# A change to a kernel

A Trainium2 kernel in Tile for eight cores. Each change is traced through the code before it is run; then its result is given, and at the end why.

## The inputs

From the reference program:

~~~python
D_MODEL = 1024
BATCH = 1
SEQ = 1024
DEPTH = 2
CTX_LEN = 256
GRID_W = 64
GMLP_HEADS = 4
GMLP_HEAD_DIM = 64
GMLP_CHUNK = 128
W_A = GMLP_HEADS * GMLP_HEAD_DIM
DIFF_HEADS = 4
DIFF_HEAD_DIM = 64
DIFF_V_DIM = 2 * DIFF_HEAD_DIM
W_B = DIFF_HEADS * DIFF_V_DIM
CONV_GROUPS = 4
CONV_GROUP_DIM = 64
CONV_WIDTH = 3
W_C = CONV_GROUPS * CONV_GROUP_DIM
D_MIX = W_A + W_B + W_C
D_IN = 3 * W_A + 4 * W_B + 4 * W_C
KV_START = 3 * W_A + W_B
KV_END = KV_START + 2 * W_B
Q_BLOCK = 128
ROPE_BASE = 10000.0
ROPE_PAIRS = DIFF_HEAD_DIM // 4
EPS = 1e-6
kernel_name = "hybrid_parallel_heads_dit_trunk"
_drawn_inputs = setup_float32
def setup_float32(seed: int = 0) -> dict:
    key = jax.random.key(0)
    ks = jax.random.split(key, 24)
    f32 = jnp.float32
    nrm = lambda k, shape, s: jax.random.normal(k, shape, f32) * s
    return {
        "x": nrm(ks[0], (BATCH, SEQ, D_MODEL), 1.0),
        "c": nrm(ks[1], (BATCH, D_MODEL), 1.0),
        "ctx": nrm(ks[2], (BATCH, CTX_LEN, D_MODEL), 1.0),
        "c_ctx": nrm(ks[3], (D_MODEL,), 1.0),
        "w_mod": nrm(ks[4], (DEPTH, D_MODEL, 3 * D_MODEL), 0.5 * D_MODEL ** -0.5),
        "b_mod": nrm(ks[5], (DEPTH, 3 * D_MODEL), 0.02),
        "norm_g": 1.0 + nrm(ks[6], (DEPTH, D_MODEL), 0.02),
        "w_in": nrm(ks[7], (DEPTH, D_MODEL, D_IN), D_MODEL ** -0.5),
        "w_out": nrm(ks[8], (DEPTH, D_MIX, D_MODEL), D_MIX ** -0.5),
        "sgu_norm_g": 1.0 + nrm(ks[9], (DEPTH, W_A), 0.02),
        "sgu_w": nrm(ks[10], (DEPTH, GMLP_HEADS, GMLP_CHUNK, GMLP_CHUNK), GMLP_CHUNK ** -0.5),
        "sgu_b": 1.0 + nrm(ks[11], (DEPTH, GMLP_HEADS, GMLP_CHUNK), 0.02),
        "lambda_q1": nrm(ks[12], (DEPTH, DIFF_HEAD_DIM), 0.1),
        "lambda_k1": nrm(ks[13], (DEPTH, DIFF_HEAD_DIM), 0.1),
        "lambda_q2": nrm(ks[14], (DEPTH, DIFF_HEAD_DIM), 0.1),
        "lambda_k2": nrm(ks[15], (DEPTH, DIFF_HEAD_DIM), 0.1),
        "subln_g": 1.0 + nrm(ks[16], (DEPTH, DIFF_V_DIM), 0.02),
        "conv_w": nrm(ks[17], (DEPTH, CONV_WIDTH, W_C), CONV_WIDTH ** -0.5),
        "conv_b": nrm(ks[18], (DEPTH, W_C), 0.02),
        "final_g": 1.0 + nrm(ks[19], (D_MODEL,), 0.02),
    }
def setup_float32(seed=0):
    import zlib
    import numpy as np
    out = dict(_drawn_inputs(seed))
    spreads = {}
    factors = {'ctx': 2.97,
     'norm_g': 6.203,
     'sgu_norm_g': 64.0,
     'sgu_b': 64.0,
     'lambda_q1': 7.455,
     'lambda_k1': 5.764,
     'lambda_q2': 6.372,
     'lambda_k2': 8.0,
     'subln_g': 64.0,
     'conv_b': 63.278,
     'final_g': 8.046}
    for name, (base, spread) in spreads.items():
        noise = np.random.default_rng([zlib.crc32(name.encode()), seed]).standard_normal(out[name].shape)
        drawn = base * np.exp(spread * noise) if base else spread * noise
        out[name] = __import__('jax').numpy.asarray(drawn.astype(out[name].dtype))
    for name, factor in factors.items():
        out[name] = (out[name] * factor).astype(out[name].dtype)
    return out
def setup_inputs():
    return {k: jnp.asarray(v).astype(jnp.bfloat16) for k, v in setup_float32(0).items()}
~~~

## The kernel

This version passes the check below. Parts that the changes do not touch are left out, as marked.

~~~python
import math
import numpy as np
import concourse.bass as bass
import concourse.tile as tile
from concourse import mybir
from concourse.libnrt import PhysicalAddress, get_dma_mask_from_physical, logical_to_physical_core_id
F32 = mybir.dt.float32
BF16 = mybir.dt.bfloat16
ACTF = mybir.ActivationFunctionType
ALU = mybir.AluOpType
AX = mybir.AxisListType
P = 128
NC = 8
D = 1024
KT = 8
TL = 128
TC = 32
T = TL + TC
DEPTH = 2
EPS = 1e-6
WINDOW = 3
WBUFS = 8
ALL8 = ("core_a", "core_b", "hbm")
GROUPS = [list(range(NC))]
COL_Q, COL_K, COL_V = 768, 1280, 1792
COL_U, COL_AV, COL_AZ = 0, 256, 512
COL_BZ, COL_CB, COL_CC, COL_CX, COL_CZ = 2304, 2816, 3072, 3328, 3584
KV_K, KV_V, KV_VC, KV_N = 0, 640, 1152, 1280
def input_shard_spec():
    return {
        "x": (None, ALL8, None),
        "ctx": (None, ALL8, None),
        "w_mod": (None, None, ALL8),
        "b_mod": (None, ALL8),
    }
def _rope_table():
    inv = 10000.0 ** (-np.arange(16, dtype=np.float32) / 16.0)
    tab = np.zeros((NC, P, 2, TL), np.float32)
    tok = np.arange(NC * TL)
    row, col = (tok // 64).astype(np.float32), (tok % 64).astype(np.float32)
    for d in range(P):
        dd = d % 64
        axis, half, pair = dd // 32, (dd % 32) // 16, dd % 16
        ang = ((row if axis == 0 else col) * inv[pair]).astype(np.float32)
        tab[:, d, 0, :] = np.cos(ang).reshape(NC, TL)
        tab[:, d, 1, :] = (np.sin(ang) * (-1.0 if half == 0 else 1.0)).reshape(NC, TL)
    return tab
SHUF = [(i + 16) % 32 for i in range(32)]
def kernel(tc, ins, outs):
    with (
        tc.sbuf_pool(name="const", bufs=1) as cp,
        tc.sbuf_pool(name="wts", bufs=1) as wp,
        tc.sbuf_pool(name="work", bufs=1) as sp,
        tc.psum_pool(name="psS", bufs=2) as psS,
        tc.psum_pool(name="psW", bufs=2) as psW,
        tc.manual_schedule(),
    ):
        _body(tc, ins, outs, cp, wp, sp, psS, psW)
def _sel_table():
    sel = np.zeros((DEPTH * 4, DEPTH, 2, P), np.float32)
    for l in range(DEPTH):
        for ct in range(2):
            for hh in range(2):
                sel[l * 4 + 2 * ct + hh, l, ct, hh * 64 : hh * 64 + 64] = 1.0
    return sel.reshape(DEPTH * 4, DEPTH * 2 * P).astype(mybir.dt.np(BF16))
def _body(tc, ins, outs, cp, wp, sp, psS, psW):
# ... lines 67 to 72 left out
    halo_d = [nc.dram_tensor(f"halo_d{l}", [NC + 2, 4, 256], F32) for l in range(DEPTH)]
    gate_d = nc.dram_tensor("gate_d", [16, P], F32)
    vnc_d = nc.dram_tensor("vnc_d", [NC * TC, 256], BF16)
    def wbank(dt=F32):
        return psW.tile([P, 512 if dt == F32 else 1024], dt, name="wb", tag="w")
    def stile(name, dt=F32):
        return psS.tile([P, 1536 if dt == F32 else 3072], dt, name=name, tag="S")
    def rsqrt16(eng, y, x):
        shp = list(x.shape)
        n = int(np.prod(shp[1:]))
        t = sp.tile([P, n], F32, name="nwt", tag="nwt%d" % n, bufs=2)
        t = t[0 : shp[0], :]
        eng.tensor_scalar(y.bitcast(I32), x.bitcast(I32), -0.5, float(0x5F3759DF), ALU.mult, ALU.add)
        for c in (3.0, 12.0):
            if n == 1:
                eng.tensor_scalar(t, y, x, y, ALU.mult, ALU.mult)
                eng.tensor_scalar(y, t, -c, y, ALU.add, ALU.mult)
            else:
                eng.tensor_tensor(t, y, y, ALU.mult)
                eng.tensor_tensor(t, t, x, ALU.mult)
                if eng is pool:
                    eng.tensor_scalar(t, t, -c, None, ALU.add)
                    eng.tensor_tensor(y, t, y, ALU.mult)
                else:
                    eng.scalar_tensor_tensor(y, t, -c, y, ALU.add, ALU.mult)
    def rsqrt1(eng, y, x):
        rsqrt16(eng, y, x)
        eng.tensor_scalar(y, y, 1.0 / 16, None, ALU.mult)
    stream = []
    win = [WINDOW]
    gate_on = []
    def after(i, j):
        tc.add_manual_dep(
            i.ins, j.ins.name,
            mybir.DependencyInfo(mybir.DependencyClass.Sync, mybir.DependencyReason.DATA),
            reason="weight stream order",
        )
    def wdma(dst, src):
        i = sync.dma_start(out=dst, in_=src)
        w = win[0]
        if len(stream) >= w:
            after(i, stream[-w])
        if gate_on:
            after(i, gate_on.pop())
        stream.append(i)
    def warm(n, w=512):
        pw_ = wbank()
        for _ in range(n):
            pe.matmul(pw_[:, 0:w], ones[:], warmsrc[:, 0:w], start=True, stop=True)
    qz = cp.tile([P, 2, 4, T], BF16, name="qz")
    wt = {}
    def load_w(l, name, c0, n=512, into=None, off=0, mid=None):
        if name == "cz":
            t = wp.tile([P, KT, 256], BF16, name=f"w_{name}{l}", tag="wcz")
        elif into is None:
            t = wp.tile([P, KT, 512], BF16, name=f"w_{name}{l}", tag="wbig", bufs=WBUFS)
# ... lines 129 to 138 left out
    def load_wmod(l):
        t = wp.tile([P, KT, 384], BF16, name=f"wmod{l}", tag="wmod")
        for a in range(2):
            wdma(t[:, 4 * a : 4 * a + 4, :], ins["w_mod"][l, a * 512 : a * 512 + 512, :].rearrange("(k p) c -> p k c", p=P))
        return t
    def load_wout(l):
        t = wp.tile([P, KT, D], BF16, name=f"wout{l}", tag="wout")
        for a in range(4):
            wdma(t[:, 2 * a : 2 * a + 2, :], ins["w_out"][l, a * 256 : a * 256 + 256, :].rearrange("(k p) c -> p k c", p=P))
        wt[(l, "out")] = t
    cvec = cp.tile([16, P], BF16, name="cvec")
# ... lines 150 to 152 left out
    xin = sp.tile([P, D], BF16, name="xin")
    act.dma_start(out=xin[:], in_=ins["x"][0])
    cin = sp.tile([TC, D], BF16, name="cin")
    act.dma_start(out=cin[:], in_=ins["ctx"][0])
    vec1 = cp.tile([22, P], BF16, name="vec1")
    identf = cp.tile([P, P], F32, name="identf")
# ... lines 159 to 165 left out
    ident = cp.tile([P, P], BF16, name="ident")
    ones = cp.tile([P, P], BF16, name="ones")
    onesf = cp.tile([P, P], F32, name="onesf")
    epst = cp.tile([P, 1], F32, name="epst")
    junk = cp.tile([P, 1], F32, name="junk")
    zt = cp.tile([4, 256], F32, name="zt")
    lrhs = cp.tile([P, 2, DEPTH], F32, name="lrhs")
    dve.memset(ones[:], 1.0)
    warmsrc = cp.tile([P, 512], BF16, name="warmsrc")
# ... lines 175 to 182 left out
    modrow = [cp.tile([6, P], F32, name=f"modrow{l}") for l in range(DEPTH)]
    modall = [cp.tile([48, P], F32, name=f"modall{l}") for l in range(DEPTH)]
    mc0 = tc.collective(replica_groups=GROUPS, shared_outs=[modall[0][:]], sems=1)
    mcc = mc0.__enter__()
    vec2 = cp.tile([34, P], BF16, name="vec2")
# ... lines 188 to 191 left out
    for i, n in enumerate(["lambda_q1", "lambda_k1", "lambda_q2", "lambda_k2"]):
        pool.dma_start(out=vec2[30 + i : 31 + i, :], in_=ins[n][:, :].rearrange("l d -> (l d)").unsqueeze(0))
    pool.dma_start(out=vec2[0:8, :], in_=ins["final_g"][:].rearrange("(k p) -> k p", p=P))
    pv = wbank(BF16)
    pe.transpose(pv[:, 0:16], cvec[:], ident[0:16, 0:16])
    cs = cp.tile([P, 16], F32, name="cs")
    dve.tensor_copy(cs[:], pv[:, 0:16])
    ce = cp.tile([P, 16], F32, name="ce")
    act.activation(ce[:], cs[:], ACTF.Exp, scale=-1.0)
    dve.tensor_scalar(ce[:], ce[:], 1.0, None, ALU.add)
    dve.reciprocal(ce[:], ce[:])
    silc = cp.tile([P, 2, KT], BF16, name="silc")
    dve.tensor_tensor(silc[:].rearrange("p a k -> p (a k)"), ce[:], cs[:], ALU.mult)
    act.activation(junk[:], epst[:], ACTF.Sqrt)
    V1 = cp.tile([P, 22], F32, name="V1")
    V2 = cp.tile([P, 34], F32, name="V2")
    modT = [cp.tile([P, 24, 2], F32, name=f"modT{l}") for l in range(DEPTH)]
    amul = [cp.tile([P, KT, 2], F32, name=f"amul{l}") for l in range(DEPTH)]
    def mod_mm(l):
        pm = wbank()
        for j in range(3):
            for k in range(KT):
                pe.matmul(
                    pm[:, 2 * j : 2 * j + 2], wmod[l][:, k, j * P : (j + 1) * P], silc[:, :, k],
                    start=(k == 0), stop=(k == KT - 1),
                )
        return pm
    def mod_rows(l, pm):
        mod_c(l, pm)
        return mod_t(l)
    mcs = {}
    def mod_c(l, pm):
        mc = mcs[l] = cp.tile([P, 3, 2], F32, name=f"mc{l}")
        dve.tensor_tensor(
            mc[:], pm[:, 0:6].rearrange("p (j c) -> p j c", c=2),
            V1[:, 16 + 3 * l : 19 + 3 * l].unsqueeze(2).to_broadcast([P, 3, 2]), ALU.add,
        )
    def mod_t(l):
        mc = mcs[l]
        pr = wbank()
        pe.transpose(pr[0:6, 0:P], mc[:].rearrange("p j c -> p (j c)"), identf[:])
        return dve.tensor_copy(modrow[l][:], pr[0:6, 0:P])
    def mod_finish(l):
        pm = wbank()
        pe.transpose(pm[:, 0:48], modall[l][:], identf[0:48, 0:48])
        dve.tensor_copy(modT[l][:].rearrange("p t c -> p (t c)"), pm[:, 0:48])
        dve.scalar_tensor_tensor(
            amul[l][:], modT[l][:, 8:16, :], 1.0, V1[:, l * 8 : l * 8 + 8].unsqueeze(2).to_broadcast([P, KT, 2]),
            ALU.add, ALU.mult,
        )
    xT = sp.tile([P, KT, T], F32, name="xT")
# ... lines 243 to 252 left out
    sq = sp.tile([P, KT, T], BF16, name="sq")
    sd = sp.tile([P, T], F32, name="sd")
    rstd = sp.tile([P, T], F32, name="rstd")
    xr = sp.tile([P, KT, T], F32, name="xr")
# ... lines 257 to 262 left out
    def ssq_to_rstd(n):
        pss = wbank()
        for k in range(KT):
            pe.matmul(pss[:, 0:n], ones[:], sq[:, k, 0:n], start=(k == 0), stop=(k == KT - 1))
        act.activation(sd[:, 0:n], pss[:, 0:n], ACTF.Sqrt, bias=epst[:], scale=1.0 / D)
        dve.reciprocal(rstd[:, 0:n], sd[:, 0:n])
    load_w(0, "k", COL_K)
    mcc.remote_dma_broadcast_einops(modall[0][:], modrow[0][:], remote_sem=mcc.sems[0], repeat="R c f -> S (R c) f")
    mcc.wait_inc(mcc.sems[0], 16, acquire=[modall[0][:]])
    mc0.__exit__(None, None, None)
    ssq_to_rstd(T)
    warm(4)
    dve.tensor_tensor(xr[:, :, TL:T], xc_, rstd[:, TL:T].unsqueeze(1).to_broadcast([P, KT, TC]), ALU.mult)
    for k in range(KT):
        dve.tensor_tensor(xr[:, k, 0:TL], xl[:, k, :], rstd[:, 0:TL], ALU.mult)
# ... lines 278 to 280 left out
    hcw = cp.tile([P, 20], F32, name="hcw")
    sub = cp.tile([P, DEPTH], F32, name="sub")
    nlam = cp.tile([P, DEPTH], F32, name="nlam")
    def setup_vectors(pv2):
        dve.tensor_copy(V2[:], pv2[:, 0:34])
        dve.tensor_scalar(hcw[:], V2[:, 8:28], 0.5, None, ALU.mult)
        for l in range(DEPTH):
            dve.tensor_scalar(
# ... lines 289 to 296 left out
    def setup_lambda():
        pl = wbank()
        pe.matmul(pl[:, 0:4], onesf[:], lrhs[:].rearrange("p a l -> p (a l)"), start=True, stop=True)
        lex = cp.tile([P, 2 * DEPTH], F32, name="lex")
        act.activation(lex[:], pl[:, 0:4], ACTF.Exp)
        dve.tensor_tensor(nlam[:], lex[:, DEPTH : 2 * DEPTH], lex[:, 0:DEPTH], ALU.subtract)
        for l in range(DEPTH):
            dve.tensor_scalar(nlam[:, l : l + 1], nlam[:, l : l + 1], -lam_init[l], None, ALU.add)
    gate_on.append(mrow)
    load_w(0, "v", COL_V)
    ropet = cp.tile([P, 2, TL], F32, name="ropet")
# ... lines 308 to 310 left out
    wsr = cp.tile([P, DEPTH * 4, P], BF16, name="wsr")
    wsc = cp.tile([TC, 4, P], BF16, name="wsc")
    poff = (pid_s % 4) * TC
    sgub = cp.tile([8, P], BF16, name="sgub")
    sgubc = cp.tile([4, TC], BF16, name="sgubc")
    selb = cp.tile([8, DEPTH * 2 * P], BF16, name="selb")
# ... lines 317 to 330 left out
    def load_rest():
        wmod[1] = load_wmod(1)
        for l in range(DEPTH):
            sync.dma_start(out=halo_d[l][0], in_=zt[:])
            sync.dma_start(out=halo_d[l][NC + 1], in_=zt[:])
    wsT = cp.tile([P, DEPTH * 4, P], BF16, name="wsT")
    wscT = cp.tile([P, 4, TC], BF16, name="wscT")
    bsb = cp.tile([P, DEPTH * 2, P], BF16, name="bsb")
    bsc = cp.tile([P, 2, TC], BF16, name="bsc")
    def setup_sgu(ps):
# ... lines 341 to 347 left out
        for i in range(4):
            pe.matmul(ps[:, i * P : (i + 1) * P], selb[:, i * P : (i + 1) * P], sgub[:], start=True, stop=True)
        for ct in range(2):
            pe.matmul(ps[:, 768 + ct * TC : 768 + (ct + 1) * TC], selb[0:4, ct * P : (ct + 1) * P], sgubc[:], start=True, stop=True)
        return pv2
    def setup_sgu_out(ps):
        pw, pw2 = ps[:, 1024:1536].bitcast(BF16), ps[:, 512:768].bitcast(BF16)
        act.copy(wsT[:].rearrange("p i q -> p (i q)"), pw)
        act.copy(wscT[:].rearrange("p i q -> p (i q)"), pw2[:, 0 : 4 * TC])
        act.mul(bsb[:].rearrange("p i q -> p (i q)"), ps[:, 0:512], 0.5)
        act.mul(bsc[:].rearrange("p i q -> p (i q)"), ps[:, 768 : 768 + 2 * TC], 0.5)
    for l in range(DEPTH):
        upd = l < DEPTH - 1
        TT = T if upd else TL
        h = sp.tile([P, KT, T], BF16, name="h")
# ... lines 363 to 367 left out
        hc = sp.tile([P, KT, TC], F32, name="hc")
        cb_ = lambda ap: ap.to_broadcast([P, KT, TC])
        if l > 0:
            pool.tensor_tensor(hc[:], xT[:, :, TL:T], cb_(amul[l][:, :, 1:2]), ALU.mult)
            pool.tensor_tensor(hc[:], hc[:], cb_(rstd[:, TL:T].unsqueeze(1)), ALU.mult)
        else:
            pool.tensor_tensor(hc[:], xr[:, :, TL:T], cb_(amul[l][:, :, 1:2]), ALU.mult)
        pool.tensor_tensor(h[:, :, TL:T], hc[:], cb_(modT[l][:, 0:8, 1:2]), ALU.add)
        dh = (0, 3, 6) if l > 0 else (4, 5, 6, 7)
        def h_dve(k):
            dve.tensor_scalar(
                h[:, k, 0:TL], xr[:, k, 0:TL], amul[l][:, k, 0:1], modT[l][:, k, 0:1], ALU.mult, ALU.add
            )
        for k in range(KT):
# ... lines 382 to 391 left out
        if l > 0:
            xg = wp.tile([P, 2, D], F32, name="xg", tag="wbig", bufs=WBUFS)
# ... lines 394 to 396 left out
            fg = sp.tile([P, D], BF16, name="fg", tag="sq")
        kkl = sp.tile([P, NC, 640], BF16, name=f"kkg{l}", tag="kkg")
        vvl = sp.tile([P, NC, 640], BF16, name=f"vvg{l}", tag="vvg")
        shared = [kkl[:], vvl[:], halo_d[l][1 : NC + 1]]
        if upd:
            shared += [vnc_d[:, :]]
        coll = tc.collective(replica_groups=GROUPS, shared_outs=shared, sems=4 if upd else 3)
        cc = coll.__enter__()
        def proj(dst, w, ntok=T, tok0=0):
            for c in range(w.shape[2] // P):
                for k in range(KT):
                    pe.matmul(
                        dst(c), w[:, k, c * P : (c + 1) * P], h[:, k, tok0 : tok0 + ntok],
                        start=(k == 0), stop=(k == KT - 1),
                    )
        def pair(ps, n):
            return lambda c: ps[:, (c // 2) * 512 + (c % 2) * T : (c // 2) * 512 + (c % 2) * T + n]
        def v3(ps, o):
            return ps[:, o : o + 2 * T].rearrange("p (c t) -> p c t", t=T)
        kks = sp.tile([P, 640], BF16, name="kks")
        kvs = sp.tile([P, 640], BF16, name="kvs")
        def rope(ps, dst, scale, eng):
            ksh = sp.tile([P, 2, TL], F32, name="ksh", bufs=2)
            dve.stream_shuffle(ksh[:], ps[:, :, 0:TL], SHUF)
            t1 = sp.tile([P, 2, TL], F32, name="t1", bufs=2)
            dve.scalar_tensor_tensor(
                t1[:], ps[:, :, 0:TL], scale, ropet[:, 0:1, :].to_broadcast([P, 2, TL]), ALU.mult, ALU.mult
            )
            t2 = sp.tile([P, 2, TL], F32, name="t2", bufs=2)
            dve.scalar_tensor_tensor(
                t2[:], ksh[:], scale, ropet[:, 1:2, :].to_broadcast([P, 2, TL]), ALU.mult, ALU.mult
            )
            if eng is dve:
                eng.tensor_tensor(dst[:, :, 0:TL], t1[:], t2[:], ALU.add)
            else:
                for m in range(2):
                    r_ = slice(m * 64, m * 64 + 64)
                    eng.tensor_tensor(qz[r_, m, dst, 0:TL], t1[r_], t2[r_], ALU.add)
        ks = kks[:].rearrange("p (h t) -> p h t", t=T)
        pk = [wbank(), wbank()]
# ... lines 437 to 452 left out
        def send_k():
            cc.remote_dma_broadcast_einops(kkl[:], kks[:], remote_sem=cc.sems[0], repeat="R p f -> S p R f")
        if not upd:
            send_k()
# ... lines 457 to 465 left out
        def send_v():
            cc.remote_dma_broadcast_einops(vvl[:], kvs[:], remote_sem=cc.sems[-1], repeat="R p f -> S p R f")
        if True:
            if not upd:
# ... lines 470 to 492 left out
            vn = sp.tile([P, 256], BF16, name="vn")
            gss = sp.tile([P, 2], F32, name="gss")
            gsq = sp.tile([P, 256], BF16, name="gsq")
            vnc = sp.tile([TC, 256], BF16, name="vnc")
            gv = sp.tile([P, 2, 256], F32, name="gv")
            rs_ = sp.tile([P, 4], F32, name="rs_")
# ... lines 499 to 503 left out
            for col, (src, np_) in srcs:
                act.activation(gsq[0:np_, :], gv[0:np_, col, :], ACTF.Square, accum_out=gss[0:np_, col : col + 1])
            dve.tensor_scalar(rs_[:, 0:nv], gss[:, 0:nv], 1.0 / 256, EPS, ALU.mult, ALU.add)
            rsqrt16(dve, rs_[:, 2 : 2 + nv], rs_[:, 0:nv])
            dve.tensor_scalar(vn[:], gv[:, 0, :], rs_[:, 2:3], 1.0 / 16, ALU.mult, ALU.mult)
            if upd:
                dve.tensor_scalar(vnc[:], gv[0:TC, 1, :], rs_[0:TC, 3:4], 1.0 / 16, ALU.mult, ALU.mult)
            gu = sp.tile([P, 2, T], F32, name="gu")
            act.activation(gu[:, :, 0:TT], v3(pu, 1024)[:, :, 0:TT], ACTF.Gelu_apprx_tanh)
            if upd:
                cc.remote_dma_broadcast_einops(vnc_d[:, :], vnc[:], remote_sem=cc.sems[2], repeat="R p f -> S (R p) f")
            tb = sp.tile([P, 2, 164], F32, name="tb")
            for j, w in [(0, 1), (129, 2)] + ([(163, 1)] if upd else []):
                dve.memset(tb[:, :, j : j + w], 0.0)
            pc = stile("pc")
            proj(pair(pc, TT), wt[(l, "ccx")], TT)
            ccs = sp.tile([P, 2, T], F32, name="ccs")
            pcc, pcx = v3(pc, 0), v3(pc, 512)
            act.copy(ccs[:, :, 0:TT], pcc[:, :, 0:TT])
            dve.tensor_tensor(tb[:, :, 1 : 1 + TL], pcx[:, :, 0:TL], ccs[:, :, 0:TL], ALU.mult)
            ed = sp.tile([P, 2, 4], F32, name="ed")
            dve.tensor_copy(ed[:, :, 0:2], tb[:, :, 1:129:127])
            if upd:
                dve.tensor_tensor(tb[:, :, 131 : 131 + TC], pcx[:, :, TL:T], ccs[:, :, TL:T], ALU.mult)
                dve.tensor_copy(ed[:, :, 2:4], tb[:, :, 131:163:31])
            else:
                dve.memset(ed[:, :, 2:4], 0.0)
        def edges():
            pe_ = wbank()
            for c in range(2):
                pe.transpose(pe_[0:4, c * P : (c + 1) * P], ed[:, c, :], identf[:])
            edr = sp.tile([4, 256], F32, name="edr")
            dve.tensor_copy(edr[:], pe_[0:4, 0:256])
            cc.remote_dma_broadcast_einops(
                halo_d[l][1 : NC + 1].rearrange("r e f -> (r e) f"), edr[:], remote_sem=cc.sems[1], repeat="R e f -> S (R e) f"
            )
        hal = sp.tile([P, 2, 4], F32, name="hal")
        def halo_in():
            cc.wait_inc(cc.sems[1], 16, acquire=[halo_d[l][1 : NC + 1]])
            if upd:
                cc.wait_inc(cc.sems[2], 16, acquire=[vnc_d[:, :]])
            coll.__exit__(None, None, None)
            for e, j, s in [(1, 0, 0), (0, 1, 2)] + ([(3, 2, 0), (2, 3, 2)] if upd else []):
                sync.dma_start(
                    out=hal[:, :, j : j + 1],
                    in_=halo_d[l][bass.ds(pid_s + s, 1), e, :].rearrange("o (c p) -> p c o", p=P),
                )
            if upd:
                sync.dma_start(out=vnca[:], in_=vnc_d[bass.ds((pid_s // 4) * P, P), :])
                load_wout(0)
                for nm, c0 in [("k", COL_K), ("v", COL_V), ("q", COL_Q), ("uv", COL_U), ("ccx", COL_CC)]:
                    load_w(1, nm, c0)
                t_ = load_w(1, "az", COL_AZ, 256)
                load_w(1, "cb", COL_CB, 256, into=t_, off=256)
                load_w(1, "cz", COL_CZ, 256)
                load_w(1, "bz", COL_BZ)
                load_wout(1)
        if upd:
            vnca = sp.tile([P, 256], BF16, name="vnca")
            mcoll = []
            def mod_a():
                mod_c(l + 1, mod_mm(l + 1))
            def next_mod():
                mod_t(l + 1)
                c2 = tc.collective(replica_groups=GROUPS, shared_outs=[modall[l + 1][:]], sems=1)
                cc2 = c2.__enter__()
                mcoll.extend([c2, cc2])
                cc2.remote_dma_broadcast_einops(modall[l + 1][:], modrow[l + 1][:], remote_sem=cc2.sems[0], repeat="R c f -> S (R c) f")
            def next_mod3():
                c2, cc2 = mcoll
                cc2.wait_inc(cc2.sems[0], 16, acquire=[modall[l + 1][:]])
                c2.__exit__(None, None, None)
        y = sp.tile([P, 8, T], BF16, name="y")
        uz = sp.tile([P, 2, T], F32, name="uz")
        gc = sp.tile([P, 2, T], F32, name="gc")
        cbz = sp.tile([P, 2, T], F32, name="cbz")
        g2b = sp.tile([P, 4, T], F32, name="g2b")
        def job(nm, g2, b=0):
            w = wt[(l, nm)]
            ps = wbank()
            proj(lambda c: ps[:, c * T : c * T + TT], w[:, :, 256 * b : 256 * b + 256], TT)
            psv = ps[:, 0 : 2 * T].rearrange("p (c t) -> p c t", t=T)[:, :, 0:TT]
            if nm == "cb":
                return lambda: dve.tensor_tensor(g2, psv, gc[:, :, 0:TT], ALU.mult)
            th = sp.tile([P, 2, T], F32, name="th", tag="th", bufs=2)
            act.activation(th[:, :, 0:TT], psv, ACTF.Tanh, scale=0.5)
            return lambda: dve.scalar_tensor_tensor(g2, th[:, :, 0:TT], 1.0, psv, ALU.add, ALU.mult)
        job_b = [lambda b=b: job("bz", g2b[:, 2 * b : 2 * b + 2, 0:TT], b) for b in range(2)]
        mxs = sp.tile([P, 2, T], F32, name="mxs")
        def sgu_mix(tok0, n, v, w, b, wo):
            pmx = wbank()
            for hh in range(4):
                pe.matmul(
                    pmx[(hh % 2) * 64 : (hh % 2) * 64 + 64, (hh // 2) * n : (hh // 2) * n + n],
                    v[:, hh * 64 : hh * 64 + 64], w[:, wo + hh, :], start=True, stop=True,
                )
            def rest():
                for ct in range(2):
                    dve.scalar_tensor_tensor(
                        mxs[:, ct, tok0 : tok0 + n], pmx[:, ct * n : ct * n + n],
                        hcw[:, 16 + l * 2 + ct : 17 + l * 2 + ct], b[:, ct, :], ALU.mult, ALU.add,
                    )
            return rest
        def mix_lat():
            sgu_mix(0, TL, vn, wsT, bsb[:, l * 2 : l * 2 + 2], l * 4)()
        def mix_ctx():
            f = sgu_mix(TL, TC, vnca, wscT, bsc, 0)
            def rest():
                f()
                ya()
            return rest
        def ya():
            pool.tensor_tensor(y[:, 0:2, TL:T], mxs[:, :, TL:T], uz[:, :, TL:T], ALU.mult)
        cva = sp.tile([P, 2, 162], F32, name="cva")
        def conv(w):
            W = 162 if upd else 128
            for ct in range(2):
                wv = hcw[:, (l * 3 + w) * 2 + ct : (l * 3 + w) * 2 + ct + 1]
                c_ = cva[:, ct, 0:W]
                if w == 1:
                    bv = hcw[:, 12 + l * 2 + ct : 13 + l * 2 + ct]
                    dve.tensor_scalar(c_, tb[:, ct, 1 : 1 + W], wv, bv, ALU.mult, ALU.add)
                else:
                    dve.scalar_tensor_tensor(c_, tb[:, ct, w : w + W], wv, c_, ALU.mult, ALU.add)
        ja = job("az", uz[:, :, 0:TT])
        conv(1)
        ja()
        mix_lat()
        edges()
        if upd:
            send_v()
        dve.tensor_tensor(uz[:, :, 0:TT], uz[:, :, 0:TT], gu[:, :, 0:TT], ALU.mult)
        idl = sp.tile([P, P], F32, name="idl")
        job_cz = lambda: job("cz", gc[:, :, 0:TT])
        job_cb = lambda: job("cb", cbz[:, :, 0:TT])
        if upd:
            job_cz()()
            job_cb()()
        act.activation(junk[:], epst[:], ACTF.Exp)
        if l == 0:
            setup_lambda()
        pool.tensor_scalar(idl[:], identf[:], nlam[:, l : l + 1], None, ALU.mult)
        def side_taps():
            conv(0)
            conv(2)
            dve.tensor_tensor(y[:, 0:2, 0:TL], mxs[:, :, 0:TL], uz[:, :, 0:TL], ALU.mult)
        def conv_fix():
            w_ = hcw[:, l * 6 : l * 6 + 6].rearrange("p (w c) -> p c w", c=2)[:, :, 0:3:2]
            cor = sp.tile([P, 2, 4], F32, name="cor")
            for j, a, b in [(0, 0, 128)] + ([(2, 130, 162)] if upd else []):
                pool.tensor_tensor(cor[:, :, j : j + 2], hal[:, :, j : j + 2], w_, ALU.mult)
                e_ = cva[:, :, a : b : b - a - 1]
                pool.tensor_tensor(e_, e_, cor[:, :, j : j + 2], ALU.add)
        def conv_c():
            pool.tensor_tensor(y[:, 6:8, 0:TL], cva[:, :, 0:TL], cbz[:, :, 0:TL], ALU.mult)
            if upd:
                pool.tensor_tensor(y[:, 6:8, TL:T], cva[:, :, 130:162], cbz[:, :, TL:T], ALU.mult)
        def kview(h_, r0, r1, t0, t1):
            return kkl[:, r0:r1, h_ * T + t0 : h_ * T + t1]
        vct = sp.tile([P, 4, NC, TC], BF16, name="vct", tag="cin")
        vcx = sp.tile([P, 2, 512], BF16, name="vcx", tag="xin")
        cc.wait_inc(cc.sems[0], 16, acquire=[kkl[:]])
        cc.wait_inc(cc.sems[-1], 16, acquire=[vvl[:]])
        pool.tensor_copy(vct[:], vvl[:, :, 512:640].rearrange("p r (h t) -> p h r t", t=TC))
        def ctx_values():
            vct2 = vct[:].rearrange("p h r t -> p h (r t)")
            pvx = wbank(BF16)
            for kt in range(2):
                for h_ in range(4):
                    pe.transpose(
                        pvx[:, kt * 512 + h_ * P : kt * 512 + (h_ + 1) * P],
                        vct2[:, h_, kt * P : (kt + 1) * P], ident[:],
                    )
            act.copy(vcx[:].rearrange("p a b -> p (a b)"), pvx[:])
        def vtile(kt, h_):
            if kt < NC:
                return vvl[:, kt, h_ * P : (h_ + 1) * P]
            return vcx[:, kt - NC, h_ * P : (h_ + 1) * P]
        class U:
            pass
        def scores(u, m):
            S = stile("S")
            if u.h == "c":
                for h_ in range(4):
                    pe.matmul(
                        S[h_ * TC : (h_ + 1) * TC, 0:256], qz[:, m, h_, TL:T],
                        kview(h_, 0, 8, TL, T), start=True, stop=True, tile_position=(0, h_ * TC),
                    )
                n = 256
            else:
                lq = qz[:, m, u.h, 0:TL]
                for c in range(2):
                    pe.matmul(S[:, c * 512 : (c + 1) * 512], lq, kview(u.h, 4 * c, 4 * c + 4, 0, TL), start=True, stop=True)
                pe.matmul(S[:, 1024:1280], lq, kview(u.h, 0, 8, TL, T), start=True, stop=True)
                n = 1280
            u.S.append((S, n))
        def rowmax(u, m):
            S, n = u.S[m]
            u.nm = sp.tile([P, 1], F32, name="nm", bufs=4)
            dve.tensor_reduce(u.nm[:], S[:, 0:n], AX.X, ALU.max, negate=True)
        def expo(u, m):
            S, n = u.S[m]
            Pm = sp.tile([P, 1280], BF16, name="Pm", bufs=4)
            act.activation(Pm[:, 0:n], S[:, 0:n], ACTF.Exp, bias=u.nm[:], accum_out=u.sm[:, m : m + 1])
            u.P.append(Pm)
            if m == 0:
                pool.tensor_scalar(es[:, u.i : u.i + 1], u.sm[:, 0:1], u.sm[:, 0:1], EPS, ALU.mult, ALU.mult)
        def norms(u):
            r = sp.tile([P, 1], F32, name="r", bufs=2)
            dve.reciprocal(r[:], u.sm[:, 1:2])
            dg = sp.tile([P, P], BF16, name="dg", bufs=2)
            dve.tensor_scalar(dg[:], idl[:], r[:], u.sm[:, 0:1], ALU.mult, ALU.mult)
            u.dg = [ident, dg]
        def turn(u, c0, eng):
            n = min(4, u.kts - c0)
            pa = wbank()
            for j in range(n):
                for m in range(2):
                    pe.matmul(
                        pa[:, j * P : (j + 1) * P], u.P[m][:, (c0 + j) * P : (c0 + j + 1) * P], u.dg[m][:],
                        start=(m == 0), stop=(m == 1),
                    )
            dst = u.aT[:, c0 : c0 + n, :].rearrange("p a b -> p (a b)")
            def copy():
                if eng is act:
                    act.copy(dst, pa[:, 0 : n * P])
                else:
                    dve.tensor_copy(dst, pa[:, 0 : n * P])
            return copy
        def values(u, S=None):
            po = wbank() if S is None else S[:, 1408:1536]
            if u.h == "c":
                for h_ in range(4):
                    for kt in range(2):
                        pe.matmul(
                            po[h_ * TC : (h_ + 1) * TC, 0:P], u.aT[:, kt, h_ * TC : (h_ + 1) * TC], vtile(NC + kt, h_),
                            start=(kt == 0), stop=(kt == 1), tile_position=(0, h_ * TC),
                        )
            else:
                for kt in range(10):
                    pe.matmul(po[:, 0:P], u.aT[:, kt, :], vtile(kt, u.h), start=(kt == 0), stop=(kt == 9))
            def evac():
                osq = sp.tile([P, P], BF16, name="osq", bufs=2)
                act.activation(osq[:], po[:, 0:P], ACTF.Square, accum_out=oss[:, u.i : u.i + 1])
                u.oB = sp.tile([P, P], BF16, name="oB", bufs=5)
                act.copy(u.oB[:], po[:, 0:P])
            return evac
        es = sp.tile([P, 5], F32, name="es", bufs=2)
        oss = sp.tile([P, 5], F32, name="oss", bufs=2)
        osd = sp.tile([P, 5], F32, name="osd", bufs=2)
        orr = sp.tile([P, 5], F32, name="orr", bufs=2)
        def diag(u, eng):
            dgo = sp.tile([P, P], BF16, name="dgo", bufs=4)
            eng.tensor_scalar(dgo[:], ident[:], orr[:, u.i : u.i + 1], None, ALU.mult)
            return dgo
        def srt(u):
            act.activation(osd[:, u.i : u.i + 1], oss[:, u.i : u.i + 1], ACTF.Sqrt, bias=es[:, u.i : u.i + 1], scale=1.0 / P)
        def rcp(u):
            dve.reciprocal(orr[:, u.i : u.i + 1], osd[:, u.i : u.i + 1])
        def finish(us, ds):
            pt = wbank()
            for j, u in enumerate(us):
                pe.matmul(pt[:, j * P : (j + 1) * P], u.oB[:], ds[j][:], start=True, stop=True)
            hs = [u for u in us if u.h != "c"]
            n = len(hs)
            if n:
                h0 = hs[0].h
                dve.scalar_tensor_tensor(
                    y[:, 2 + h0 : 2 + h0 + n, 0:TL], pt[:, 0 : n * P].rearrange("p (a t) -> p a t", t=TL), sub[:, l : l + 1],
                    g2b[:, h0 : h0 + n, 0:TL], ALU.mult, ALU.mult,
                )
            if n < len(us):
                dve.scalar_tensor_tensor(
                    y[:, 2:6, TL:T], pt[:, n * P : (n + 1) * P].rearrange("p (a t) -> p a t", t=TC), sub[:, l : l + 1],
                    g2b[:, :, TL:T], ALU.mult, ALU.mult,
                )
        units = []
        for h_ in ["c", 0, 1, 2, 3] if upd else [0, 1, 2, 3]:
            u = U()
            u.h, u.P, u.dg, u.S, u.i = h_, [], [], [], len(units)
            u.kts = 2 if h_ == "c" else 10
            units.append(u)
        nu = len(units)
        ne = 1
        early = [v for v in units[:ne] if v.h != "c"] + [v for v in units[:ne] if v.h == "c"]
        def early_rstd():
            pool.tensor_scalar(oss[:, 0:ne], oss[:, 0:ne], 1.0 / P, None, ALU.mult)
            pool.tensor_tensor(oss[:, 0:ne], oss[:, 0:ne], es[:, 0:ne], ALU.add)
            rsqrt1(pool, orr[:, 0:ne], oss[:, 0:ne])
            edg.extend(diag(v, pool) for v in early)
        edg = []
        pxs, first = [], set()
        pcol = lambda co: (co // 3) * 512 + (co % 3) * TT
        def oproj(cts, cos=range(8)):
            px = pxs[0]
            if not upd:
                for a in range(2):
                    for ct in cts:
                        pe.matmul(
                            px[:, a * 512 : a * 512 + 512], y[:, ct, 0:TL], wt[(l, "out")][:, ct, a * 512 : a * 512 + 512],
                            start=(a not in first), stop=(ct == 5),
                        )
                        first.add(a)
                return
            for co in cos:
                for ct in cts:
                    pe.matmul(
                        px[:, pcol(co) : pcol(co) + TT], wt[(l, "out")][:, ct, co * P : (co + 1) * P], y[:, ct, 0:TT],
                        start=(co // 3 not in first), stop=(ct == 5 and co in (2, 5, 7)),
                    )
                    first.add(co // 3)
        def oproj_ac():
            pxs.append(stile("px"))
            oproj([6])
        if upd:
            fill = {
                (0, 0): [job_b[0]],
                (0, 1): [job_b[1], lambda: warm(2)],
                (1, 1): [halo_in, ctx_values, lambda: warm(2)],
                (2, 1): [conv_fix, conv_c],
                (3, 1): [early_rstd, mix_ctx],
                (4, 2): [oproj_ac, lambda: finish(early, edg)],
            }
        else:
            halo_in()
            sync.dma_start(out=gate_d[:, :], in_=modall[l][32:48, :])
            sync.dma_start(
                out=gb, in_=gate_d[:, :].rearrange("(o c) f -> c o f", c=2)[0].partition_broadcast(P)
            )
            sync.dma_start(out=fg[:], in_=ins["final_g"][:].partition_broadcast(P))
            outg = [wp.tile([P, 4, D], BF16, name=f"outg{a}", tag="wbig", bufs=WBUFS) for a in range(2)]
            for a in range(2):
                pool.memset(outg[a][:], 0.0)
            finc = tc.collective(replica_groups=GROUPS, shared_outs=[o[:] for o in outg], sems=2)
            fin = finc.__enter__()
            fill = {
                (0, 0): [job_cz],
                (0, 1): [job_cb, ctx_values],
                (1, 1): [conv_fix, job_b[0]],
                (2, 1): [conv_c, early_rstd, job_b[1]],
                (3, 2): [oproj_ac, lambda: finish(early, edg)],
            }
        later = []
        prev = pprev = None
        for u in units:
            u.sm = sp.tile([P, 2], F32, name="sm", bufs=3)
            u.aT = sp.tile([P, 10, P], BF16, name="aT", bufs=3)
        scores(units[0], 0)
        def run_fill(key):
            for f in fill.get(key, []):
                r_ = f()
                if callable(r_):
                    later.append(r_)
        for i, u in enumerate(units):
            rowmax(u, 0)
            expo(u, 0)
            scores(u, 1)
            run_fill((i, 0))
            if i == 0:
                side_taps()
            if prev:
                norms(prev)
            todo, later = later, []
            for f in todo:
                f()
            rowmax(u, 1)
            if prev:
                turn(prev, 0, act)()
                c1 = turn(prev, 4, dve) if prev.kts > 4 else None
            expo(u, 1)
            if i + 1 < nu:
                scores(units[i + 1], 0)
            if prev and c1:
                c1()
                turn(prev, 8, act if i + 1 < nu else dve)()
            run_fill((i, 2))
            if pprev:
                values(pprev)()
            run_fill((i, 1))
            pprev, prev = prev, u
        u = prev
        act.activation(junk[:], epst[:], ACTF.Sqrt)
        norms(u)
        mid = units[ne : nu - 1]
        for v in mid[:-1]:
            srt(v)
        turn(u, 0, act)()
        c1 = turn(u, 4, dve)
        values(pprev)()
        srt(pprev)
        c1()
        turn(u, 8, dve)()
        oproj([7])
        values(u)()
        srt(u)
        dve.reciprocal(orr[:, ne : nu - 1], osd[:, ne : nu - 1])
        mdg = [diag(v, dve) for v in mid]
        oproj([0])
        if upd:
            mod_a()
        else:
            oproj([2])
        finish(mid, mdg)
        rcp(u)
        udg = diag(u, dve)
        oproj([1])
        finish([u], [udg])
        if upd:
            for g in range(3):
                for co in range(3 * g, min(3 * g + 3, 8)):
                    oproj([2, 3, 4, 5], [co])
            next_mod()
        else:
            oproj([3, 4, 5])
        if upd:
            warm(8)
        if upd:
            px = pxs[0]
            for g in range(3):
                c0, n = 3 * g, min(3, 8 - 3 * g)
                if upd:
                    xc = sp.tile([P, 3, TC], F32, name="xc", bufs=2)
                    dve.tensor_tensor(
                        xc[:, 0:n, :], px[:, g * 512 : g * 512 + n * T].rearrange("p (c t) -> p c t", t=T)[:, :, TL:T],
                        modT[l][:, 16 + c0 : 16 + c0 + n, 1:2].to_broadcast([P, n, TC]), ALU.mult,
                    )
                    pool.tensor_tensor(xT[:, c0 : c0 + n, TL:T], xT[:, c0 : c0 + n, TL:T], xc[:, 0:n, :], ALU.add)
                for co in range(c0, c0 + n):
                    dve.scalar_tensor_tensor(
                        xT[:, co, 0:TL], px[:, pcol(co) : pcol(co) + TL], modT[l][:, 16 + co, 0:1], xT[:, co, 0:TL], ALU.mult, ALU.add
                    )
                act.activation(sq[:, c0 : c0 + n, 0:TT], xT[:, c0 : c0 + n, 0:TT], ACTF.Square)
            if upd:
                next_mod3()
                mod_finish(l + 1)
    px = pxs[0]
    H = D // 2
    xo = sp.tile([P, D], F32, name="xo", tag="xr")
    fss = sp.tile([P, 4], F32, name="fss")
    fsq = sp.tile([P, H], BF16, name="fsq")
    ob = sp.tile([P, D], BF16, name="ob", tag="xin")
    cA, cB = slice(0, H), slice(H, D)
    dve.tensor_tensor(xo[:, cA], px[:, cA], gb[:, cA], ALU.mult)
    pool.tensor_tensor(xo[:, cA], xo[:, cA], xtok[:, cA], ALU.add)
    dve.tensor_tensor(xo[:, cB], px[:, cB], gb[:, cB], ALU.mult)
    dve.tensor_tensor(xo[:, cB], xo[:, cB], xtok[:, cB], ALU.add)
    for a, c_ in enumerate((cA, cB)):
        act.activation(fsq[:], xo[:, c_], ACTF.Square, accum_out=fss[:, a : a + 1])
    for c_ in (cA, cB):
        dve.tensor_tensor(gb[:, c_], xo[:, c_], fg[:, c_], ALU.mult)
    dve.tensor_tensor(fss[:, 2:3], fss[:, 0:1], fss[:, 1:2], ALU.add)
    act.activation(fss[:, 3:4], fss[:, 2:3], ACTF.Sqrt, bias=epst[:], scale=1.0 / D)
    frs = sp.tile([P, 1], F32, name="frs")
    dve.reciprocal(frs[:], fss[:, 3:4])
    dve.tensor_scalar(ob[:, cA], gb[:, cA], frs[:], None, ALU.mult)
    act.activation(ob[:, cB], gb[:, cB], ACTF.Copy, scale=frs[:])
    for arm in tc.SwitchCoreId([mybir.EngineType.Pool]):
# ... lines 961 to 964 left out
        fin.remote_dma(
            outg[rank // 4][:, rank % 4, :], ob[:], remote_sem=fin.sems[rank // 4], local_sem=None,
            pid=d_.pnc, routing_id=d_.rid, dma_engine_mask=get_dma_mask_from_physical(arm.pa.phys, dst),
        )
        if rank == 0:
            for a in range(2):
                fin.wait_inc(fin.sems[a], 64 >> a, acquire=[outg[a][:]])
    finc.__exit__(None, None, None)
    for a in range(2):
        sync.dma_start(out=out[0, a * 512 : a * 512 + 512, :].rearrange("(r p) f -> p r f", p=P), in_=outg[a][:])
~~~

## The check

Each version is built for the chip and then run in the instruction-level simulator with its race detector on. The run must end, and the outputs must be finite and agree with the reference within bounds. A version can fail by a data race, a semaphore race, a deadlock, NaN or inf, wrong values, a read of memory that it has not written, or a refusal by the build. The simulator fills memory that was never written with NaN and refuses most reads of bytes that still belong to an earlier tile. Tile gives a tile its slot at its first write; tiles of one tag take their slots in the order in which the code first writes them, while other ready work may be reordered; a deadlock over slots is found when the kernel is built. The race detector takes semaphore waits and drains, with what follows from them, as order. Queue order serves between TensorE's matmuls and transposes, except in the row-tile case below; on another engine it does not order a compute instruction's write after an earlier compute instruction's read, whatever the distance. It also counts as data races, when nothing orders them, two engines on one PSUM bank and 32-partition quadrant, reads included; two matmuls from different row tiles of one tiling mode into one bank and quadrant; and two Pool instructions in which different Q7 cores both read or both write the same 16 partitions, the cores being counted from each operand's start partition. A wait on an engine's compute instruction covers its earlier compute instructions. Most reads of SBUF or PSUM bytes last written under another tensor's name are refused, padding included.

## Change 1, to the kernel above

~~~diff
--- before.py
+++ after.py
@@ -617,14 +617,17 @@
         cva = sp.tile([P, 2, 162], F32, name="cva")
         def conv(w):
             W = 162 if upd else 128
-            for ct in range(2):
-                wv = hcw[:, (l * 3 + w) * 2 + ct : (l * 3 + w) * 2 + ct + 1]
-                c_ = cva[:, ct, 0:W]
-                if w == 1:
+            c_ = cva[:, :, 0:W]
+            wv = hcw[:, (l * 3 + w) * 2 : (l * 3 + w) * 2 + 2].unsqueeze(2).to_broadcast([P, 2, W])
+            if w == 1:
+                for ct in range(2):
+                    wv = hcw[:, (l * 3 + w) * 2 + ct : (l * 3 + w) * 2 + ct + 1]
                     bv = hcw[:, 12 + l * 2 + ct : 13 + l * 2 + ct]
-                    dve.tensor_scalar(c_, tb[:, ct, 1 : 1 + W], wv, bv, ALU.mult, ALU.add)
-                else:
-                    dve.scalar_tensor_tensor(c_, tb[:, ct, w : w + W], wv, c_, ALU.mult, ALU.add)
+                    dve.tensor_scalar(cva[:, ct, 0:W], tb[:, ct, 1 : 1 + W], wv, bv, ALU.mult, ALU.add)
+            else:
+                ctm = sp.tile([P, 2, 162], F32, name="ctm")
+                pool.tensor_tensor(ctm[:, :, 0:W], tb[:, :, w : w + W], wv, ALU.mult)
+                pool.tensor_tensor(c_, c_, ctm[:, :, 0:W], ALU.add)
         ja = job("az", uz[:, :, 0:TT])
         conv(1)
         ja()
@@ -646,7 +649,7 @@
         def side_taps():
             conv(0)
             conv(2)
-            dve.tensor_tensor(y[:, 0:2, 0:TL], mxs[:, :, 0:TL], uz[:, :, 0:TL], ALU.mult)
+            pool.tensor_tensor(y[:, 0:2, 0:TL], mxs[:, :, 0:TL], uz[:, :, 0:TL], ALU.mult)
         def conv_fix():
             w_ = hcw[:, l * 6 : l * 6 + 6].rearrange("p (w c) -> p c w", c=2)[:, :, 0:3:2]
             cor = sp.tile([P, 2, 4], F32, name="cor")
@@ -663,8 +666,9 @@
         vct = sp.tile([P, 4, NC, TC], BF16, name="vct", tag="cin")
         vcx = sp.tile([P, 2, 512], BF16, name="vcx", tag="xin")
         cc.wait_inc(cc.sems[0], 16, acquire=[kkl[:]])
-        cc.wait_inc(cc.sems[-1], 16, acquire=[vvl[:]])
-        pool.tensor_copy(vct[:], vvl[:, :, 512:640].rearrange("p r (h t) -> p h r t", t=TC))
+        def v_in():
+            cc.wait_inc(cc.sems[-1], 16, acquire=[vvl[:]])
+            pool.tensor_copy(vct[:], vvl[:, :, 512:640].rearrange("p r (h t) -> p h r t", t=TC))
         def ctx_values():
             vct2 = vct[:].rearrange("p h r t -> p h (r t)")
             pvx = wbank(BF16)
@@ -708,11 +712,11 @@
             u.P.append(Pm)
             if m == 0:
                 pool.tensor_scalar(es[:, u.i : u.i + 1], u.sm[:, 0:1], u.sm[:, 0:1], EPS, ALU.mult, ALU.mult)
-        def norms(u):
+        def norms(u, eng=pool):
             r = sp.tile([P, 1], F32, name="r", bufs=2)
             dve.reciprocal(r[:], u.sm[:, 1:2])
             dg = sp.tile([P, P], BF16, name="dg", bufs=2)
-            dve.tensor_scalar(dg[:], idl[:], r[:], u.sm[:, 0:1], ALU.mult, ALU.mult)
+            eng.tensor_scalar(dg[:], idl[:], r[:], u.sm[:, 0:1], ALU.mult, ALU.mult)
             u.dg = [ident, dg]
         def turn(u, c0, eng):
             n = min(4, u.kts - c0)
@@ -819,6 +823,7 @@
             fill = {
                 (0, 0): [job_b[0]],
                 (0, 1): [job_b[1], lambda: warm(2)],
+                (1, 0): [v_in],
                 (1, 1): [halo_in, ctx_values, lambda: warm(2)],
                 (2, 1): [conv_fix, conv_c],
                 (3, 1): [early_rstd, mix_ctx],
@@ -838,7 +843,7 @@
             fin = finc.__enter__()
             fill = {
                 (0, 0): [job_cz],
-                (0, 1): [job_cb, ctx_values],
+                (0, 1): [v_in, job_cb, ctx_values],
                 (1, 1): [conv_fix, job_b[0]],
                 (2, 1): [conv_c, early_rstd, job_b[1]],
                 (3, 2): [oproj_ac, lambda: finish(early, edg)],
@@ -883,7 +888,7 @@
             pprev, prev = prev, u
         u = prev
         act.activation(junk[:], epst[:], ACTF.Sqrt)
-        norms(u)
+        norms(u, dve)
         mid = units[ne : nu - 1]
         for v in mid[:-1]:
             srt(v)
~~~

### Trace

1. The diff, hunk by hunk.
 - `conv(w)`: for w of 0 and 2, two `dve.scalar_tensor_tensor` become a Pool multiply into a new tile `ctm` [P,2,162] F32 (own tag, one slot) and a Pool add into `cva`. The w == 1 branch stays on `dve`.
 - `side_taps`: the product into `y[:, 0:2, 0:TL]` moves to Pool.
 - The wait on `cc.sems[-1]` with `acquire=[vvl[:]]`, and the Pool copy into `vct`, move into a function `v_in`.
 - `norms`: the `dg` write goes to Pool by default.
 - `fill`: `v_in` goes at (1,0) for layer 0 and first at (0,1) for layer 1.
 - The last `norms(u, dve)` keeps the Vector engine.

2. `conv` shapes. For l=0, W=162: w=0 reads `tb[:, :, 0:162]` and w=2 reads `tb[:, :, 2:164]`. Column 0, columns 129 to 130 and column 163 are cleared by the memset list; 1 to 128 and 131 to 162 receive products. For l=1, W=128: w=2 reads 2 to 129, all written. `hcw[:, (l*3+w)*2 : ...+2]` gives columns 0-1 and 4-5 for l=0, and 6-7 and 10-11 for l=1. These are the same per-group scalars as before, broadcast over W with a zero step. All operands are SBUF fp32 with 128 partitions, so Pool never meets PSUM.

3. Does `ctm` race with itself? conv(0) multiplies into it and its add reads it; conv(2) asks for a new tile in the one slot, whose first write must follow the release of the old tile, and that release depends on every accessor, the add included. Queue order alone would not cover this, because on an engine other than TensorE it does not order a compute instruction's write after an earlier compute instruction's read, whatever the distance. Here the dependency is between tracked tiles, so a semaphore wait carries it. The second add reads `c_` after the first add writes it, another tracked dependency. Every operand starts at partition 0, so core k stays on partitions 16k to 16k+15. The 1296 bytes are small growth, and the total cannot be formed from the printed lines.

4. `cva` across engines: `conv(1)` writes it on `dve` before `side_taps`; `conv_fix` and `conv_c` read it on Pool later. The tile history orders these accesses.

5. `y[:, 0:2, 0:TL]` on Pool: `mxs` comes from `mix_lat`, and `uz` from the in-place `dve` product with `gu`; both precede `side_taps`. `oproj([0])` and `oproj([1])` read `y` at the end as tracked reads. `ya` writes only TL:T. Closed.

6. `norms` on Pool: `idl` is an SBUF tile, and `r` and `u.sm[:, 0:1]` are [P,1] F32 pointers sharing a dtype. `es` already has a Pool `tensor_scalar` of that form. `dg` has two slots; the third unit's write needs the release after the first unit's `turn` matmuls. Those are written before the next `norms(prev)` in the loop, so no cycle appears.

7. `v_in` in layer 0. There `units` is c, 0, 1, 2, 3.
 - i=0: `scores` and `expo` need only `kkl`, whose wait on `cc.sems[0]` stays in place.
 - i=1: `run_fill((1, 0))` runs `v_in`. At the end of i=1, `run_fill((1, 1))` runs `halo_in`, which waits on sems 1 and 2 and then reaches `coll.__exit__(None, None, None)`. `ctx_values` follows.
 - i=2: `values(pprev)` for the ctx unit is the first reader of `vcx`.
 All four waits of this collective therefore stand before its exit, and `vct` is written before its transposes. `send_v` was issued before the loop, so the wait has its sender.

8. `v_in` in layer 1. Here `upd` is false and `sems=3`, so `cc.sems[-1]` is sems[2]. Where does the exit stand? In the `else:` branch that builds `fill`, the first statement is `halo_in()`, outside any fill entry. It runs `cc.wait_inc(cc.sems[1], 16, ...)` and then `coll.__exit__(None, None, None)`. Only later does that branch open `finc = tc.collective(..., sems=2)` and enter it. The unit loop starts after that, and `run_fill((0, 1))` calls `v_in`, whose first line is `cc.wait_inc(cc.sems[-1], 16, acquire=[vvl[:]])`.

9. Before the change that wait stood before the definition of `ctx_values`, ahead of the `else:` branch, hence inside the collective. After the change, layer 1 leaves `coll` with `vvl[:]`, one of its `shared` outputs, never acquired and sems[2] never waited on. It then uses `cc` after its own exit while `fin` is open. Does any other line acquire `vvl` first? The only `acquire=[vvl[:]]` is inside `v_in`, so nothing closes it. Layer 0's placement at (1,0) precedes exit; layer 1's does not. Step 7's closure covers one layer only.

10. What follows from it? A collective scope owns the semaphores given by `sems=3` and the outputs in `shared_outs`. The wait and acquire come from a scope already closed, which a builder can see without running, as a shared output left unacquired at exit or a wait on a closed collective. If it were let through, sems[2] could have gone back and been handed to `finc`, so increments for `outg` and for `vvl` could meet one wait, a semaphore race. A clear at exit could instead lose the 16 and hang. The printed lines do not show the body of `tc.collective`, and the Trainium skill does not say what its exit does. The misplaced order itself is certain on every schedule.

11. The remaining places. In layer 1, `v_in` comes before `ctx_values` in the same list, so `vct` order holds; `values` first runs at i=2. `norms(u, dve)` is the earlier form unchanged. The tag `cin` keeps its order of first writes: `cin`, then `vct` for each layer. No fault there.

12. Weighing. The Pool moves are legal and ordered. The layer-1 wait and acquire on `vvl` after `coll.__exit__` is the one fault, present in the code as built and met before any simulation. The forecast is a refusal by the build. A semaphore race on a reused semaphore comes next, then a hang; a pass remains possible if the exit neither checks nor frees anything.

Verdict before the run: the build refuses it (chance of passing: 14 in 100).

### Result

The version passed the check.

## Why change 1 passed

A near version was refused by the build:

~~~text
AssertionError: tensor_scalar on nc.gpsimd: op0=mult and op1=divide must each be one of bypass, add, subtract, mult, max, min, is_equal, is_gt, is_ge, is_le, is_lt, the Pool engine's TENSOR_SCALAR op set (neuron-cc: NCC_IXCG966 "Instruction engine check failed (Pool)"; a bit-vector op pair is a Vector-engine-only form there, NCC_IBIR766). not_equal and the bit-vector ops run on nc.vector.tensor_scalar; divide, pow, mod and abs_max on neither engine's tensor_scalar
~~~

From that version to this one:

~~~diff
--- before.py
+++ after.py
@@ -713,7 +713,9 @@
             if m == 0:
                 pool.tensor_scalar(es[:, u.i : u.i + 1], u.sm[:, 0:1], u.sm[:, 0:1], EPS, ALU.mult, ALU.mult)
-        def norms(u):
+        def norms(u, eng=pool):
+            r = sp.tile([P, 1], F32, name="r", bufs=2)
+            dve.reciprocal(r[:], u.sm[:, 1:2])
             dg = sp.tile([P, P], BF16, name="dg", bufs=2)
-            pool.tensor_scalar(dg[:], idl[:], u.sm[:, 0:1], u.sm[:, 1:2], ALU.mult, ALU.divide)
+            eng.tensor_scalar(dg[:], idl[:], r[:], u.sm[:, 0:1], ALU.mult, ALU.mult)
             u.dg = [ident, dg]
         def turn(u, c0, eng):
@@ -887,5 +889,5 @@
         u = prev
         act.activation(junk[:], epst[:], ACTF.Sqrt)
-        norms(u)
+        norms(u, dve)
         mid = units[ne : nu - 1]
         for v in mid[:-1]:
~~~

The easiest place to break was `norms`, which moves the `dg` product from `dve` to Pool. The near version passed `u.sm[:, 1:2]` with `ALU.divide` straight to `pool.tensor_scalar`, and the build refused it: the message lists Pool's TENSOR_SCALAR operations and `divide` is not among them. That rule comes from the message. In this version `dve.reciprocal(r[:], u.sm[:, 1:2])` forms the inverse first, and the Pool instruction uses only `ALU.mult, ALU.mult`, both on the list. `r` is written before the product reads it, a tracked dependency.

The moved wait is harmless too. `cc.wait_inc` by default executes nothing and holds no engine: it declares that the semaphore will gain 16, and this core's later accesses to `vvl` wait for that count. In layer 1 it now follows `coll.__exit__`, but still stands before the first local read of `vvl`, the `pool.tensor_copy` into `vct` on the next line; the `vtile` reads come later. The run shows that the builder accepts this order.

The `conv` products stay ordered because `ctm` and `cva` are tracked tiles, so the Pool instructions that depend on each other get waits.

On a chip. No chip run of this version is shown, and a pass in the simulator leaves that open.

The trace in hindsight. Step 10 went wrong. Step 9 read the order correctly: `halo_in()` leaves `coll`, and `v_in` declares `cc.sems[-1]` afterwards. Step 10 then assumed, unchecked, that leaving the scope demands every acquire or frees the semaphores, and it built a refusal, a semaphore race and a hang on that. The passing kernel shows one part: `halo_in()` in the layer-1 branch runs `coll.__exit__` before the loop, while `vtile` reads `vvl` long after, so exit does not end use of the shared output. Its wait on `vvl` stood before the exit, so it does not show what a later declaration does. One thing that remained to check was whether the declaration precedes the first reader, and `v_in` answers that. Step 12's ranking fell with it. Whether a declaration after exit is accepted was not shown by a printed line, only by the run; a forecast of refusal needed a rule, and none was named.

Step 6 checked the pointers of the Pool `tensor_scalar` but did not name its operations; `ALU.mult` already stands in the passing Pool `es` line. That line is not quite "of that form", as step 6 put it: it takes one pointer and the immediate `EPS`, where `norms` takes two pointers.

To carry over. When an elementwise instruction moves to Pool, check each of its ALU operations against what Pool's form accepts, as well as its operands. When a `wait_inc` with `acquire=` moves, check that it still precedes the first local access to that buffer before inferring anything from the scope's exit.
